# Output phase: SBUF order of the merge-stage buffers and how their first use is ordered against the sample memory phase's stores

A Trainium2 kernel in raw Bass, reviewed for correctness before it was run.

## The reference

~~~python
import math, functools
import jax, jax.numpy as jnp
from jax import lax
import numpy as np
D_MODEL = 1024
BATCH = 1
SEQ = 2048
DEPTH = 1
DEC_BATCH = 8
DEC_SEQ = 4
PAST_LEN = 8192
PAGE_SIZE = 128
PLE_DIM = 256
EPS = 1e-6
A_HEADS = 4
A_DQK = 128
A_DV = 256
A_QK = A_HEADS * A_DQK
A_WIDTH = A_HEADS * A_DV
CONV_W = 4
CHUNK = 64
FORGET_BIAS = 3.0
B_HEADS = 8
B_KV = 2
B_HD = 128
B_WIDTH = B_HEADS * B_HD
IDX_HEADS = 8
IDX_DIM = 64
TOPK_MAX = 256
Q_BLOCK = 128
IN_SPLITS = (
    ('a_q', A_QK), ('a_k', A_QK), ('a_v', A_WIDTH), ('a_i', A_HEADS), ('a_f', A_HEADS),
    ('a_o', A_WIDTH), ('a_z', A_WIDTH),
    ('b_q', B_WIDTH), ('b_k', B_KV * B_HD), ('b_v', B_KV * B_HD), ('b_iq', IDX_HEADS * IDX_DIM),
    ('b_ik', IDX_DIM), ('b_iw', IDX_HEADS), ('b_z', B_WIDTH),
    ('g_a', D_MODEL), ('g_b', D_MODEL),
)
IN_COLS = sum(n for _, n in IN_SPLITS)
kernel_name = 'hybrid_mlstm_dsa_parallel_decode_step'
def rmsnorm(x, g):
    xf = x.astype(jnp.float32)
    y = xf * lax.rsqrt(jnp.mean(xf * xf, axis=-1, keepdims=True) + EPS)
    return (y * g.astype(jnp.float32)).astype(x.dtype)
def split_cols(h):
    names = [nm for nm, _ in IN_SPLITS]
    cuts = np.cumsum([n for _, n in IN_SPLITS])[:-1].tolist()
    return dict(zip(names, jnp.split(h, cuts, axis=-1)))
def causal_conv(u, buf, w, b):
    T = u.shape[1]
    up = jnp.concatenate([buf.astype(u.dtype), u], axis=1)
    y = b + w[0] * up[:, 0:T]
    for j in range(1, CONV_W):
        y = y + w[j] * up[:, j:j + T]
    return jax.nn.silu(y), up[:, up.shape[1] - (CONV_W - 1):]
def mlstm_chunkwise(q, k, v, i_pre, f_pre, C0, n0, m0, chunk):
    f32 = jnp.float32
    B, T, H, _ = q.shape
    nc = T // chunk
    def to_chunks(a):
        a = a.astype(f32).reshape((B, nc, chunk) + a.shape[2:])
        return jnp.moveaxis(jnp.moveaxis(a, 3, 2), 1, 0)
    xs = (to_chunks(q), to_chunks(k), to_chunks(v), to_chunks(i_pre),
          to_chunks(jax.nn.log_sigmoid(f_pre.astype(f32))))
    causal = jnp.tril(jnp.ones((chunk, chunk), dtype=bool))
    def step(carry, blk):
        C, n, m = carry
        qb, kb, vb, ib, lfb = blk
        b = jnp.cumsum(lfb, axis=-1)
        inter = b + m[..., None]
        logd = jnp.where(causal, b[..., :, None] - b[..., None, :] + ib[..., None, :], -jnp.inf)
        m_t = jnp.maximum(inter, jnp.max(logd, axis=-1))
        dmat = jnp.exp(logd - m_t[..., None])
        w_inter = jnp.exp(inter - m_t)
        s = jnp.einsum('bhtd,bhsd->bhts', qb, kb) * dmat
        num = jnp.einsum('bhts,bhsv->bhtv', s, vb) + w_inter[..., None] * jnp.einsum('bhvd,bhtd->bhtv', C, qb)
        den = jnp.sum(s, axis=-1) + w_inter * jnp.einsum('bhd,bhtd->bht', n, qb)
        h = num / jnp.maximum(jnp.abs(den), jnp.exp(-m_t))[..., None]
        m_new = m_t[..., -1]
        w_prev = jnp.exp(b[..., -1] + m - m_new)
        w_s = jnp.exp(b[..., -1:] - b + ib - m_new[..., None])
        C_new = w_prev[..., None, None] * C + jnp.einsum('bhs,bhsv,bhsd->bhvd', w_s, vb, kb)
        n_new = w_prev[..., None] * n + jnp.einsum('bhs,bhsd->bhd', w_s, kb)
        return (C_new, n_new, m_new), h
    (C, n, m), h = lax.scan(step, (C0.astype(f32), n0.astype(f32), m0.astype(f32)), xs)
    h = jnp.moveaxis(jnp.moveaxis(h, 0, 1), 2, 3).reshape(B, T, H, v.shape[-1])
    return h, C, n, m
def mlstm_branch(parts, conv_buf, C0, n0, m0, chunk, conv_w, conv_b, if_bias, norm_a):
    B, T, _ = parts['a_q'].shape
    qk, conv_new = causal_conv(jnp.concatenate([parts['a_q'], parts['a_k']], axis=-1), conv_buf, conv_w, conv_b)
    q = qk[..., :A_QK].reshape(B, T, A_HEADS, A_DQK) * (A_DQK ** -0.5)
    k = qk[..., A_QK:].reshape(B, T, A_HEADS, A_DQK)
    v = parts['a_v'].reshape(B, T, A_HEADS, A_DV)
    i_pre = parts['a_i'] + if_bias[:A_HEADS]
    f_pre = parts['a_f'] + if_bias[A_HEADS:]
    h, C, n, m = mlstm_chunkwise(q, k, v, i_pre, f_pre, C0, n0, m0, chunk)
    h = h * lax.rsqrt(jnp.mean(h * h, axis=-1, keepdims=True) + EPS)
    h = (h.reshape(B, T, A_WIDTH) * norm_a.astype(jnp.float32)).astype(parts['a_v'].dtype)
    y = jax.nn.sigmoid(parts['a_o']) * h * jax.nn.silu(parts['a_z'])
    return y, (C, n, m, conv_new)
def indexer_scores(iq, iw, ik, visible):
    r = jax.nn.relu(jnp.einsum('bthd,bsd->bths', iq.astype(jnp.float32), ik.astype(jnp.float32)) * (IDX_DIM ** -0.5))
    sc = jnp.einsum('bths,bth->bts', r, iw.astype(jnp.float32) * (IDX_HEADS ** -0.5))
    return jnp.where(visible[None], sc, -jnp.inf)
def sparse_attend(q, k_sel, v_sel, valid):
    s = jnp.einsum('btngd,btknd->btngk', q.astype(jnp.float32), k_sel.astype(jnp.float32)) * (B_HD ** -0.5)
    s = jnp.where(valid[:, :, None, None, :], s, -jnp.inf)
    p = jax.nn.softmax(s, axis=-1)
    return jnp.einsum('btngk,btknd->btngd', p, v_sel.astype(jnp.float32))
def dsa_prompt(q, k, v, iq, iw, ik):
    B, S = q.shape[:2]
    topk = min(TOPK_MAX, S // 4)
    nb = S // Q_BLOCK
    key_pos = jnp.arange(S)
    bidx = jnp.arange(B)[:, None, None]
    def blk(a):
        return jnp.moveaxis(a.reshape((B, nb, Q_BLOCK) + a.shape[2:]), 1, 0)
    def one(xs):
        qb, iqb, iwb, t0 = xs
        qpos = t0 + jnp.arange(Q_BLOCK)
        visible = key_pos[None, :] <= qpos[:, None]
        _, sel = lax.top_k(indexer_scores(iqb, iwb, ik, visible), topk)
        valid = sel <= qpos[None, :, None]
        return sparse_attend(qb, k[bidx, sel], v[bidx, sel], valid)
    o = lax.map(one, (blk(q), blk(iq), blk(iw), jnp.arange(nb) * Q_BLOCK))
    return jnp.moveaxis(o, 0, 1).reshape(B, S, B_WIDTH)
def dsa_sample(q, k, v, iq, iw, ik, cache_k, cache_v, cache_ik, page_table):
    B, T = q.shape[:2]
    L = PAST_LEN + T
    topk = min(TOPK_MAX, L // 4)
    ik_past = cache_ik[page_table].reshape(B, PAST_LEN, IDX_DIM).astype(ik.dtype)
    ik_all = jnp.concatenate([ik_past, ik], axis=1)
    qpos = PAST_LEN + jnp.arange(T)
    visible = jnp.arange(L)[None, :] <= qpos[:, None]
    _, sel = lax.top_k(indexer_scores(iq, iw, ik_all, visible), topk)
    valid = sel <= qpos[None, :, None]
    in_past = (sel < PAST_LEN)[..., None, None]
    bidx = jnp.arange(B)[:, None, None]
    ps = jnp.minimum(sel, PAST_LEN - 1)
    phys = page_table[bidx, ps // PAGE_SIZE]
    off = ps % PAGE_SIZE
    ns = jnp.clip(sel - PAST_LEN, 0, T - 1)
    ks = jnp.where(in_past, cache_k[phys, off].astype(k.dtype), k[bidx, ns])
    vs = jnp.where(in_past, cache_v[phys, off].astype(v.dtype), v[bidx, ns])
    return sparse_attend(q, ks, vs, valid).reshape(B, T, B_WIDTH)
def trunk_layer(x, pe, conv_buf, C0, n0, m0, chunk, attend_fn, w_in, conv_w, conv_b, if_bias, norm_a,
                w_a_proj, w_b_proj, w_out, norm_pre, norm_post, w_ple, w_ple_gate):
    B, T, _ = x.shape
    xn = rmsnorm(x, norm_pre)
    parts = split_cols(xn @ w_in)
    ya, (C, n, m, conv_new) = mlstm_branch(parts, conv_buf, C0, n0, m0, chunk, conv_w, conv_b, if_bias, norm_a)
    q = parts['b_q'].reshape(B, T, B_KV, B_HEADS // B_KV, B_HD)
    k = parts['b_k'].reshape(B, T, B_KV, B_HD)
    v = parts['b_v'].reshape(B, T, B_KV, B_HD)
    iq = parts['b_iq'].reshape(B, T, IDX_HEADS, IDX_DIM)
    ik = parts['b_ik']
    yb = attend_fn(q, k, v, iq, parts['b_iw'], ik).astype(x.dtype) * jax.nn.silu(parts['b_z'])
    merged = jax.nn.sigmoid(parts['g_a']) * (ya @ w_a_proj) + jax.nn.sigmoid(parts['g_b']) * (yb @ w_b_proj)
    x = x + rmsnorm(merged @ w_out, norm_post)
    x = x + (pe @ w_ple) * jax.nn.sigmoid(x @ w_ple_gate)
    return x, (k, v, ik, C, n, m, conv_new)
def setup_inputs(seed: int = 0) -> dict:
    key = jax.random.key(seed)
    ks = jax.random.split(key, 24)
    n_pages = PAST_LEN // PAGE_SIZE
    n_pool = (DEC_BATCH * n_pages * 5) // 4
    nrm = jax.random.normal
    f32 = jnp.float32
    page_table = jax.random.permutation(ks[0], n_pool)[:DEC_BATCH * n_pages].reshape(DEC_BATCH, n_pages).astype(jnp.int32)
    if_bias = jnp.concatenate([0.1 * nrm(ks[1], (DEPTH, A_HEADS), f32),
                               FORGET_BIAS + 0.1 * nrm(ks[2], (DEPTH, A_HEADS), f32)], axis=-1)
    return {
        'x_prompt': nrm(ks[3], (BATCH, SEQ, D_MODEL), f32),
        'x_sample': nrm(ks[4], (DEC_BATCH, DEC_SEQ, D_MODEL), f32),
        'cache_k': nrm(ks[5], (DEPTH, n_pool, PAGE_SIZE, B_KV, B_HD), f32),
        'cache_v': nrm(ks[6], (DEPTH, n_pool, PAGE_SIZE, B_KV, B_HD), f32),
        'cache_idx_k': nrm(ks[7], (DEPTH, n_pool, PAGE_SIZE, IDX_DIM), f32),
        'page_table': page_table,
        'state_C': 0.5 * nrm(ks[8], (DEPTH, DEC_BATCH, A_HEADS, A_DV, A_DQK), f32),
        'state_n': nrm(ks[9], (DEPTH, DEC_BATCH, A_HEADS, A_DQK), f32),
        'state_m': nrm(ks[10], (DEPTH, DEC_BATCH, A_HEADS), f32),
        'state_conv': nrm(ks[11], (DEPTH, DEC_BATCH, CONV_W - 1, 2 * A_QK), f32),
        'p_prompt': nrm(ks[12], (DEPTH, BATCH, SEQ, PLE_DIM), f32),
        'p_sample': nrm(ks[13], (DEPTH, DEC_BATCH, DEC_SEQ, PLE_DIM), f32),
        'w_in': nrm(ks[14], (DEPTH, D_MODEL, IN_COLS), f32) * D_MODEL ** -0.5,
        'conv_w': nrm(ks[15], (DEPTH, CONV_W, 2 * A_QK), f32) * CONV_W ** -0.5,
        'conv_b': 0.01 * nrm(ks[16], (DEPTH, 2 * A_QK), f32),
        'if_bias': if_bias,
        'norm_a': 1.0 + 0.01 * nrm(ks[17], (DEPTH, A_WIDTH), f32),
        'w_a_proj': nrm(ks[18], (DEPTH, A_WIDTH, D_MODEL), f32) * A_WIDTH ** -0.5,
        'w_b_proj': nrm(ks[19], (DEPTH, B_WIDTH, D_MODEL), f32) * B_WIDTH ** -0.5,
        'w_out': nrm(ks[20], (DEPTH, D_MODEL, D_MODEL), f32) * D_MODEL ** -0.5,
        'norm_pre': 1.0 + 0.01 * nrm(ks[21], (DEPTH, D_MODEL), f32),
        'norm_post': 1.0 + 0.01 * nrm(ks[22], (DEPTH, D_MODEL), f32),
        'w_ple': nrm(ks[23], (DEPTH, PLE_DIM, D_MODEL), f32) * PLE_DIM ** -0.5,
        'w_ple_gate': nrm(jax.random.fold_in(key, 99), (DEPTH, D_MODEL, D_MODEL), f32) * D_MODEL ** -0.5,
    }
def reference(x_prompt, x_sample, cache_k, cache_v, cache_idx_k, page_table, state_C, state_n, state_m, state_conv,
              p_prompt, p_sample, w_in, conv_w, conv_b, if_bias, norm_a, w_a_proj, w_b_proj, w_out,
              norm_pre, norm_post, w_ple, w_ple_gate):
    f32 = jnp.float32
    B, T = x_prompt.shape[:2]
    Ts = x_sample.shape[1]
    yp, ys = x_prompt, x_sample
    sp_list, ss_list = [], []
    for i in range(DEPTH):
        w = (w_in[i], conv_w[i], conv_b[i], if_bias[i], norm_a[i], w_a_proj[i], w_b_proj[i], w_out[i],
             norm_pre[i], norm_post[i], w_ple[i], w_ple_gate[i])
        zero_conv = jnp.zeros((B, CONV_W - 1, 2 * A_QK), x_prompt.dtype)
        zC = jnp.zeros((B, A_HEADS, A_DV, A_DQK), f32)
        zn = jnp.zeros((B, A_HEADS, A_DQK), f32)
        zm = jnp.zeros((B, A_HEADS), f32)
        yp, sp = trunk_layer(yp, p_prompt[i], zero_conv, zC, zn, zm, math.gcd(T, CHUNK), dsa_prompt, *w)
        attend_s = functools.partial(dsa_sample, cache_k=cache_k[i], cache_v=cache_v[i],
                                     cache_ik=cache_idx_k[i], page_table=page_table)
        ys, ss = trunk_layer(ys, p_sample[i], state_conv[i], state_C[i], state_n[i], state_m[i],
                             math.gcd(Ts, CHUNK), attend_s, *w)
        sp_list.append(sp)
        ss_list.append(ss)
    def stk(lst, j):
        return jnp.stack([s[j] for s in lst])
    return (yp, ys,
            stk(sp_list, 0), stk(sp_list, 1), stk(sp_list, 2), stk(sp_list, 3), stk(sp_list, 4), stk(sp_list, 5), stk(sp_list, 6),
            stk(ss_list, 0), stk(ss_list, 1), stk(ss_list, 2), stk(ss_list, 3), stk(ss_list, 4), stk(ss_list, 5), stk(ss_list, 6))
_drawn_inputs = setup_inputs
def setup_inputs(seed=0):
    import zlib
    import numpy as np
    out = dict(_drawn_inputs(seed))
    spreads = {}
    factors = {'conv_b': 12.979,
     'norm_a': 200.0,
     'norm_pre': 2.72,
     'norm_post': 200.0,
     'cache_k': 3.892,
     'cache_v': 3.922,
     'cache_idx_k': 3.805,
     'p_prompt': 3.676,
     'p_sample': 3.66,
     'w_ple': 3.605,
     'w_ple_gate': 5.246}
    for name, (base, spread) in spreads.items():
        noise = np.random.default_rng([zlib.crc32(name.encode()), seed]).standard_normal(out[name].shape)
        drawn = base * np.exp(spread * noise) if base else spread * noise
        out[name] = __import__('jax').numpy.asarray(drawn.astype(out[name].dtype))
    for name, factor in factors.items():
        out[name] = (out[name] * factor).astype(out[name].dtype)
    return out
~~~

## The kernel before

This version failed with a data race:

~~~text
RaceCondition: Single-core race (core 0)
WRITE(out_yin0) without proper synchronization with prior op READ(sm_ya) that updates sample_memory_stored to 176, but this WRITE only waited on sample_memory_stored >= 0 since its last clear or decrement (362 increments before that are not counted). Both are SDMA packets (numbered per (queue, engine) ring, over the whole run, in the order their producers registered them): prior is packets on HWDGE queue of SP (qSPDynamicHW) engines 0,1,2,3,4,5,6,7,8,9,10,11,12,13,14,15 (#425 on engine 0); current is packets on HWDGE queue of SP (qSPDynamicHW) engines 0,1,2,3,4,5,6,7,8,9,10,11,12,13,14,15 (#42 [cut]
Prior Instruction I-22246 :  SP DMACopy wait:S[sample_memory_vector_steps]>=35 out=[dt.float32@y_scr_set+2097152:[[1024, 32], [1, 1024]]] in=[dt.float32@sm_ya_set:[[1024, 32], [1, 1024]]] queue=qSPDynamicHW mode=Copy oob_is_err=True cce_op=AluOpType.bypass single_packet=False ant_dge_precooked=True  update:S[sample_memory_stored]+=16
Current Instruction I-22879 :  SP DMACopy out=[dt.float32@out_yin0_set:[[1024, 128], [1, 1024]]] in=[dt.float32@y_scr_set:[[1024, 128], [1, 1024]]] queue=qSPDynamicHW mode=Copy oob_is_err=True cce_op=AluOpType.bypass single_packet=False ant_dge_precooked=True  update:S[output_y_loaded0]+=16
~~~

Parts that the change does not touch are left out, as marked.

~~~python
import math
from contextlib import ExitStack
import concourse.bass as bass
from concourse import mybir
F32 = mybir.dt.float32
BF16 = mybir.dt.bfloat16
I32 = mybir.dt.int32
U32 = mybir.dt.uint32
ALU = mybir.AluOpType
ACT = mybir.ActivationFunctionType
AX_X = mybir.AxisListType.X
P = 128
D = 1024
KT = D // P
SEQ = 2048
NB = SEQ // P
DB, DT = 8, 4
SR = DB * DT
ROWS = SEQ + SR
NT = NB + 1
G = 5
GW = ROWS // G
EPS = 1e-6
AH, DQK, DV = 4, 128, 256
BH, KV, HD = 8, 2, 128
IH, ID = 8, 64
TOPK = 256
PAST = 8192
PAGE = 128
PAGES = PAST // PAGE
POOL = 640
PLE = 256
NEG = -1e30
TAKEN = -3.0e38
HIDDEN = -3.2e38
C_AV, C_AI, C_AO, C_AZ = 1024, 2048, 2056, 3080
C_BQ, C_BK, C_IQ, C_IK = 4104, 5128, 5640, 6152
C_BZ, C_GA = 6224, 7248
COLS = 9296
CH = 512
ROW_CHUNKS = [C_BK, C_AV, C_AV + CH]
ROW_UNITS = NT * len(ROW_CHUNKS)
TURN_PAIRS = [C_AO + 256 * n for n in range(4)] + [C_AZ + 256 * n for n in range(4)] + \
    [C_BZ + 256 * n for n in range(4)] + [C_GA + 256 * n for n in range(8)]
R_AV, R_BKV = 0, 2 * CH
RCOLS = CH * len(ROW_CHUNKS)
G_AO, G_AZ, G_BZ, G_GA, G_GB, G_ALL = 0, 8, 16, 24, 32, 40
T_CONV, T_BQ, T_BK, T_IQ, T_ALL = 0, 8, 16, 18, 22
SMALL_END, AF_AT, SMALL = ID + 4 + IH, 96, 100
def tile_rows(n):
    return SR if isinstance(n, int) and n == NB else P
def phase_semaphores(nc, ctx, phase, adopted=()):
# ... lines 53 to 57 left out
    def sem(name):
        taken.append(nc.alloc_semaphore(f"{phase}_{name}"))
        return taken[-1]
    return sem
XTS = 4
# ... lines 63 to 82 left out
def transposed_projection_phase(nc, c, d):
    with ExitStack() as ctx:
        sb = lambda name, shape, dt=F32: ctx.enter_context(nc.sbuf_tensor(name, shape, dt))
# ... lines 86 to 109 left out
        pg = ctx.enter_context(nc.psum_tensor("pg", [P, G, 512], F32))
        pt = ctx.enter_context(nc.psum_tensor("pt", [P, 3, 512], F32))
# ... lines 112 to 125 left out
        STEPS = 10
        NP_CONV = 4
        NCONV, NWHOLE = 2 * NP_CONV, 2 * (NP_CONV + 2)
        later = turned_pairs()
        ITEMS = 2 * len(later)
        AT = G * NWHOLE
# ... lines 132 to 142 left out
        pair_stored, last_stored = [[nc.alloc_semaphore(f"turned_{n}_stored{p}") for p in range(2)] for n in ("pair", "last")]
# ... lines 144 to 422 left out
        def _(act):
# ... lines 424 to 450 left out
            LEAD = 3
# ... lines 452 to 644 left out
SETS = 2 * len(TURN_PAIRS)
RING = 4
# ... lines 647 to 673 left out
def row_projection_and_topk_phase(nc, c, d):
    with ExitStack() as ctx:
        sb = lambda name, shape, dt=F32: ctx.enter_context(nc.sbuf_tensor(name, shape, dt))
# ... lines 677 to 701 left out
        pr = ctx.enter_context(nc.psum_tensor("pr", [P, 4, 512], F32))
        pi = ctx.enter_context(nc.psum_tensor("pi", [P, 2, 2, 512], F32))
# ... lines 704 to 708 left out
        turn_stored, last_stored = [nc.alloc_semaphore(f"gate_turn_stored{p}") for p in range(2)], nc.alloc_semaphore("gate_last_stored")
# ... lines 710 to 720 left out
        ROW_AT = (R_BKV, R_AV, R_AV + CH)
        NPAIR = len(TURN_PAIRS)
# ... lines 723 to 1021 left out
AHEAD = 3
# ... lines 1023 to 1037 left out
FIRST_SAMPLE_STEP = 12
FIRST_KEYS = 4
# ... lines 1040 to 1089 left out
def prompt_mixing_phase(nc, c, d, first, load_first, inputs, load_inputs, load_memory, early):
    with ExitStack() as ctx:
        sb = lambda name, shape, dt=F32: ctx.enter_context(nc.sbuf_tensor("mix_" + name, shape, dt))
        gates_stored = c["gates_stored"]
        sem = phase_semaphores(nc, ctx, "prompt_mixing", gates_stored)
        ps = lambda name, shape: ctx.enter_context(nc.psum_tensor("mix_" + name, shape, F32))
# ... lines 1096 to 1111 left out
        KS = 4
        WIN = 2 * P - 4
# ... lines 1114 to 1124 left out
        VW = 4
# ... lines 1126 to 1152 left out
        ya_ready, ya_stored = sem("ya_ready"), nc.alloc_semaphore("prompt_ya_stored")
        oT_stored = [nc.alloc_semaphore(f"prompt_oT_stored{p}") for p in range(2)]
# ... lines 1155 to 1164 left out
        last_t, last_out, last_stored = sem("last_t"), sem("last_out"), nc.alloc_semaphore("prompt_state_stored")
        c["mixed_stored"] = [(ya_stored, 16 * NB), (oT_stored[0], 16 * NB), (oT_stored[1], 16 * NB), (last_stored, 32)]
        SCALE = float(HD) ** -0.5
# ... lines 1168 to 1680 left out
GATHERS = DB // 2
SEG_PAGES = PAGES // 4
SEG_PAST = SEG_PAGES * PAGE
SEG = SEG_PAST + DT
def sample_index_operands(nc, ctx):
    o = {}
    for name, shape, dt in (("pages0", [P, PAGE * ID], F32), ("pages1", [P, PAGE * ID], F32), ("ptab", [P, GATHERS], I32),
                            ("iqd", [P, DB, 2, IH, DT], F32), ("w2", [P, GATHERS, 2, 32], F32), ("ik", [ID, SR], F32)):
        o[name] = ctx.enter_context(nc.sbuf_tensor("si_" + name, shape, dt))
# ... lines 1690 to 1697 left out
def sample_index_projection_phase(nc, c, d, o):
    with ExitStack() as ctx:
        sb = lambda name, shape, dt=F32: ctx.enter_context(nc.sbuf_tensor("sp_" + name, shape, dt))
        sem = phase_semaphores(nc, ctx, "sample_index_projection")
        NC = C_IK + 72 - C_IQ
# ... lines 1703 to 1713 left out
        px = ctx.enter_context(nc.psum_tensor("sp_px", [P, KT, SR], F32))
        pq = ctx.enter_context(nc.psum_tensor("sp_pq", [P, 5, SR], F32))
        pw = ctx.enter_context(nc.psum_tensor("sp_pw", [SR, IH], F32))
        pwc = ctx.enter_context(nc.psum_tensor("sp_pwc", [P, GATHERS], F32))
# ... lines 1718 to 1817 left out
def sample_index_phase(nc, c, d, o):
    with ExitStack() as ctx:
        sb = lambda name, shape, dt=F32: ctx.enter_context(nc.sbuf_tensor("si_" + name, shape, dt))
        sem = phase_semaphores(nc, ctx, "sample_index")
        ps = lambda name, shape: ctx.enter_context(nc.psum_tensor("si_" + name, shape, F32))
# ... lines 1823 to 1840 left out
        NG = PAGE // 2 // 8
# ... lines 1842 to 1976 left out
ONE = 64
# ... lines 1978 to 2087 left out
MEMORY_INPUTS = 16 * (4 + 2 * DB)
def sample_memory_inputs(nc, c, d, ctx):
    sb = lambda name, shape, dt=F32: ctx.enter_context(nc.sbuf_tensor("sm_" + name, shape, dt))
    sem = phase_semaphores(nc, ctx, "sample_memory_inputs")
    C = sb("C", [P, DB, AH, 2, P])
# ... lines 2093 to 2113 left out
def sample_memory_phase(nc, c, d, inputs, early):
    with ExitStack() as ctx:
        sb = lambda name, shape, dt=F32: ctx.enter_context(nc.sbuf_tensor("sm_" + name, shape, dt))
        mixed_stored = c["mixed_stored"]
        sem = phase_semaphores(nc, ctx, "sample_memory", [done for done, _ in mixed_stored])
        ps = lambda name, shape: ctx.enter_context(nc.psum_tensor("sm_" + name, shape, F32))
# ... lines 2120 to 2150 left out
        stored = nc.alloc_semaphore("sample_memory_stored")
        c["memory_stored"] = stored, 16 * (3 + 2 * AH)
        g = Steps(sem("pool_steps"), "qz0", "fut0", "fut1", "fut2", "ones")
        v = Steps(sem("vector_steps"), "last", "bm", "qz", "m", "b", "g", "row", "gl", "wi0", "em0", "ws0", "wpr0",
# ... lines 2155 to 2391 left out
                if u >= 2:
                    pe.wait_ge(upd_done, u - 1)
                nc.tensor.matmul(update_bank[u % 2][:, :], vr[:, hh, x * P:(x + 1) * P], kwz[:, 4 * half:4 * half + 4, hh, :],
                                 start=True, stop=True).then_inc(upd_mm, 1)
            turn(0)
            for n in range(AH * DB):
                hh, b = n // DB, n % DB
                if n + 1 < AH * DB:
                    turn(n + 1)
                pe.wait_ge(c_out, n + 1)
                pe.wait_ge(v.sem, v["qz"])
                nc.tensor.matmul(pi[0:SR, hh // 2, (hh % 2) * DV:(hh % 2 + 1) * DV], qz[:, hh, b, :],
                                 cT[n % 2][:, :, :].rearrange("p x e -> p (x e)"),
                                 start=b == 0, stop=b == DB - 1).then_inc(c_used, 1)
                for at, piece in ((1, gate_rows), (2, last_rows), (4, decays), (6, spread), (8, intra)):
                    if n == at:
                        piece()
                if n >= DB + 1 and n % 2:
                    update((n - DB - 1) // 2)
            for u in range(12, 16):
                update(u)
            pe.wait_ge(v.sem, v["n0"])
            nc.tensor.matmul(pi[0:DB, 0, :], bm[:, :], kq[:, 0, :, :].rearrange("p h e -> p (h e)"), start=True, stop=True
                             ).then_inc(t.sem, t.step("n8"))
def first_weights(nc, c, d, ctx):
    sem = phase_semaphores(nc, ctx, "first_weights")
    w1 = ctx.enter_context(nc.sbuf_tensor("out_w1", [P, KT, D], F32))
    wb_loaded = sem("wb_loaded")
    def load(sp):
        sp.dma_start(w1[:, :, :], d["w_b_proj"].rearrange("a (k p) n -> (a p) k n", p=P)).then_inc(wb_loaded, 16)
    return (w1, wb_loaded), load
def first_operands(early):
    return early[:, 0:KT * GW].rearrange("p (k e) -> p k e", k=KT), \
        early[:, KT * GW:KT * GW + KT // 2 * GW].rearrange("p (k e) -> p k e", k=KT // 2)
PIECES = 4
HALVES = 2 * G
UNITS = KT * HALVES
def turn_piece(t):
    g, i = divmod(t, PIECES)
    lo = g * GW + i * P
    return g, lo, min(P, (g + 1) * GW - lo), i * P
def merge_events():
    events = []
    for g in range(G):
        for m in range(KT):
            events.append(("unit", KT * 2 * g + m))
            if m in (1, 3, 5, 6):
                events.append(("turn", PIECES * g + (1, 3, 5, 6).index(m)))
        for m in range(KT):
            events.append(("unit", KT * (2 * g + 1) + m))
            if m in (1, 2, 4, 5) and g + 1 < G:
                events.append(("gate", g, m // 4, 1 - m % 2 if m < 4 else m % 2))
    return events
PAIRS = NB // 2
PW = 2 * P
BANKS = 8
def last_group(q):
    return (PW * (q + 1) - 1) // GW
def product_entries():
    entries = [("O", 0, j) for j in range(7)]
    for q in range(PAIRS):
        o = [("O", q + 1, j) for j in range(7)] if q + 1 < PAIRS else []
        turn = [("X", q, j) for j in range(4)]
        ple = [("L", q - 1, j) for j in range(4)] if q else []
        rows = [("E", q, 0)]
        if q == 0:
            entries += o[0:5] + turn + o[5:7] + rows
        elif o:
            entries += o[0:1] + turn[0:2] + o[1:2] + turn[2:4] + o[2:3]
            for j in range(4):
                entries += ple[j:j + 1] + o[3 + j:4 + j]
            entries += rows
            if q == 2:
                entries += [("sample_out", 0, 0), ("sample_rows", 0, 0)]
            if q == 4:
                entries.append(("sample_turn", 0, 0))
        else:
            entries += turn + ple + rows + [("sample_gate", 0, 0)]
        entries += [("G", q, j) for j in range(7)]
        if q == 2:
            entries.append(("sample_sum", 0, 0))
        if q + 1 == PAIRS:
            entries.append(("sample_ple", 0, 0))
    return entries + [("L", PAIRS - 1, j) for j in range(4)]
def evacuations(entry):
    kind, _, j = entry
    if kind in ("O", "G"):
        return ("dve", 2 if j == 3 else 1) if j else ("act", 1)
    if kind == "X":
        return ("act", "dve")[j % 2], 1
    return ("dve" if kind in ("L", "sample_ple") else "act"), 1
def output_phase(nc, c, d, first, early):
    with ExitStack() as ctx:
        sb = lambda name, shape, dt=F32: ctx.enter_context(nc.sbuf_tensor("out_" + name, shape, dt))
        sem = phase_semaphores(nc, ctx, "output", [c["memory_stored"][0]])
        w1, wb_loaded = first
        na = sb("na", [P, KT])
        yb, zb = first_operands(early)
        w2 = sb("w2", [P, KT, D])
        tw, tg = (sb(n, [P, 3, KT // 2, 512]) for n in ("tw", "tg"))
        with ExitStack() as stage:
            sbs = lambda name, shape: stage.enter_context(nc.sbuf_tensor("out_" + name, shape, F32))
            yin = [sbs(f"yin{p}", [P, D]) for p in range(2)]
            gy = [sbs(f"gy{p}", [P, KT, P]) for p in range(2)]
            go = [sbs(f"go{p}", [P, KT, P]) for p in range(2)]
            zs = sbs("zs", [P, KT, P])
            yT0 = sbs("yT0", [P, KT, GW])
            gm = [sbs(f"gm{p}", [P, GW]) for p in range(4)]
            part = [sbs(f"part{p}", [P, GW]) for p in range(2)]
            mg = sbs("mg", [P, KT, GW])
            yT = [yb, yT0]
        mt = [sb(f"mt{p}", [P, KT, PW]) for p in range(2)]
        wp = sb("wp", [P, PLE // P, D])
        npost = sb("npost", [P, D])
        first_o = sb("o", [P, 2, D])
        xT = sb("xT", [P, KT, PW])
        junk = sb("junk", [P, D], BF16)
        x = [sb(f"x{p}", [P, 2, D]) for p in range(2)]
        later_o = sb("later_o", [P, 2, D])
        os = sb("os", [P, PLE])
        xTs = sb("xTs", [P, 2, P])
        st = sb("st", [P, 3, 2])
        sst = sb("sst", [P, 3])
        gate_rows = first_o
        out_rows = [first_o] + [later_o] * (PAIRS - 1)
        at = [0]
        def late(*shape):
            n = math.prod(shape)
            t = early[:, at[0]:at[0] + n]
            at[0] += n
            return t.rearrange("p (a b) -> p a b", b=shape[-1]) if len(shape) == 2 else t
        so, sg = (late(3 * KT // 2, P).rearrange("p (s k) e -> p s k e", s=3) for _ in range(2))
        peT, pe_in = late(2, PW), late(2, PLE)
        xs, mts, npost_s, gsum = late(PLE), late(KT, SR), late(PLE), late(P)
        peTs, pe_s = mts[:, 0:2, :], xTs[0:SR, :, :].rearrange("p a b -> p (a b)")
        U = [ctx.enter_context(nc.psum_tensor(f"out_u{j}", [P, 2, 512], F32)) for j in range(4)]
        y_loaded, gy_loaded, go_loaded = ([sem(f"{n}_loaded{p}") for p in range(2)] for n in ("y", "gy", "go"))
        yb_loaded, zb_loaded, z_mult, z_sig, yb_ready = (sem(n) for n in ("yb_loaded", "zb_loaded", "z_mult", "z_sig", "yb_ready"))
        gm_loaded = [sem(f"gm_loaded{p}") for p in range(4)]
        wa_loaded, wo_loaded, wg_loaded, wp_loaded, npost_loaded = (
            sem(n + "_loaded") for n in ("wa", "wo", "wg", "wp", "npost"))
        turned, yT_ready, prod_mm, evac, gate_step, added = (
            sem(n) for n in ("turned", "yT_ready", "prod_mm", "evac", "gate_step", "added"))
        wa_scaled, zs_ready, go_ready, gm_ready = (sem(n) for n in ("wa_scaled", "zs_ready", "go_ready", "gm_ready"))
        merged_stored = [sem(f"merged_stored{m}") for m in range(KT)]
        mt_loaded, x_loaded, x_stored = ([sem(f"{n}{p}") for p in range(2)] for n in ("mt_loaded", "x_loaded", "x_stored"))
        pe_loaded, sample_loaded, sample_stored = sem("pe_loaded"), sem("sample_loaded"), sem("sample_stored")
        entry_mm, evac_act, evac_dve = sem("entry_mm"), sem("evac_act"), sem("evac_dve")
        tw_step, tg_step, so_step, sg_step = sem("tw_step"), sem("tg_step"), sem("so_step"), sem("sg_step")
        sq_ready, rms_ready, norm_step, x1_ready = sem("sq_ready"), sem("rms_ready"), sem("norm_step"), sem("x1_ready")
        sig_ready, y_ready, sum_ready = sem("sig_ready"), sem("y_ready"), sem("sum_ready")
        sample_sq, sample_step = sem("sample_sq"), sem("sample_step")
        events = merge_events()
        TURNS = PIECES * G
        entries = product_entries()
        number = {e: v for v, e in enumerate(entries)}
        count = {"act": 0, "dve": 0}
        freed = {}
        for e in entries:
            engine, n = evacuations(e)
            count[engine] += n
            freed[e] = (evac_act if engine == "act" else evac_dve), count[engine]
        def bank(v):
            return U[v % BANKS // 2][:, v % 2, :]
        def done(*e):
            return number[e] + 1
        def wait_freed(eng, *e):
            eng.wait_ge(*freed[e])
        w_blocks = lambda w: (w[:, 0:4, 0:512], w[:, 0:4, 512:D], w[:, 4:8, 0:512], w[:, 4:8, 512:D])
        block = ctx.enter_context(nc.Block())
        @block.sync
        def _(sp):
            def load_piece(t):
                _, lo, w, _ = turn_piece(t)
                s = t % 2
                if t >= 2:
                    sp.wait_ge(turned, t - 1)
                sp.dma_start(yin[s][0:w, :], d["y"][lo:lo + w, :]).then_inc(y_loaded[s], 16)
                if t >= 2:
                    sp.wait_ge(yT_ready, 2 * (t - 1))
                for dst, src, done in ((gy, G_AZ, gy_loaded), (go, G_AO, go_loaded)):
                    sp.dma_start(dst[s][:, :, 0:w], d["gt"][src:src + KT, :, lo:lo + w].rearrange("k p s -> p k s")
                                 ).then_inc(done[s], 16)
            def load_yb(g):
                sp.wait_ge(prod_mm, KT * (2 * g - 1))
                sp.dma_start(yb, d["ybt"][:, :, g * GW:(g + 1) * GW].rearrange("k p s -> p k s")
                             ).then_inc(yb_loaded, 16)
            def load_zb(g, half):
                if g > 1 or half:
                    sp.wait_ge(yb_ready, 2 * (g - 1) + half)
                lo = G_BZ + KT // 2 * half
                sp.dma_start(zb, d["gt"][lo:lo + KT // 2, :, g * GW:(g + 1) * GW].rearrange("k p s -> p k s")
                             ).then_inc(zb_loaded, 16)
            load_piece(0)
            load_piece(1)
            sp.wait_ge(*c["memory_stored"])
            sp.dma_start(w2[:, :, :], d["w_a_proj"].rearrange("a (k p) n -> (a p) k n", p=P)).then_inc(wa_loaded, 16)
            sp.dma_start(na[:, :], d["norm_a"].rearrange("a (t p) -> (a p) t", p=P)).then_inc(wa_loaded, 16)
            for g in range(G):
                for t in range(PIECES * g + 2, min(PIECES * (g + 1) + 2, TURNS)):
                    load_piece(t)
                if g + 1 < G:
                    load_yb(g + 1)
                    load_zb(g + 1, 0)
                    load_zb(g + 1, 1)
            sp.wait_ge(prod_mm, UNITS - KT)
            sp.dma_start(w1[:, :, :], d["w_out"].rearrange("a (k p) n -> (a p) k n", p=P)).then_inc(wo_loaded, 16)
            def load_merged(q):
                for m in range(KT):
# ... lines 2601 to 2839 left out
            def merge_gate(e):
                act.wait_ge(gm_loaded[e % 4], 16 * (e // 4 + 1))
                nc.scalar.activation(gm[e % 4][:, :], gm[e % 4][:, :], ACT.Sigmoid).then_inc(gm_ready, 1)
            def piece_gates(t):
                w, s = turn_piece(t)[2], t % 2
                if t >= 1:
                    act.wait_ge(gate_step, 2 * t - 1)
                act.wait_ge(gy_loaded[s], 16 * (t // 2 + 1))
                nc.scalar.activation(zs[:, :, 0:w], gy[s][:, :, 0:w], ACT.Sigmoid).then_inc(zs_ready, 1)
                act.wait_ge(go_loaded[s], 16 * (t // 2 + 1))
                nc.scalar.activation(go[s][:, :, 0:w], go[s][:, :, 0:w], ACT.Sigmoid).then_inc(go_ready, 1)
            for e in range(4):
                load_gate(e)
            for m in range(3):
                merge_gate(m)
            piece_gates(0)
            for kind, e, *half in events:
                if kind == "turn":
                    if (e + 1) % PIECES:
                        piece_gates(e + 1)
                elif kind == "gate":
                    if half[1] == 0:
                        act.wait_ge(z_mult, 2 * e + half[0] + 1)
                        nc.scalar.activation(zb, zb, ACT.Sigmoid).then_inc(z_sig, 1)
                else:
                    if e + 3 < UNITS:
                        merge_gate(e + 3)
                    if e + 4 < UNITS:
                        act.wait_ge(evac, e + 1)
                        load_gate(e + 4)
                    g, m = divmod(e, 2 * KT)
                    if e == 3:
                        act.wait_ge(wa_loaded, 32)
                        for k in range(KT):
                            nc.scalar.activation(w2[:, k, :], w2[:, k, :], ACT.Copy, scale=na[:, k:k + 1]).then_inc(wa_scaled, 1)
                    if m == 2 * KT - 2 and g + 1 < G:
                        piece_gates(PIECES * (g + 1))
            def statistics(q):
                for i in range(2):
                    wait_freed(act, "O", q, 5 + i)
                    if q:
                        act.wait_ge(norm_step, 3 * q - 2)
                    nc.scalar.activation(junk[:, :], out_rows[q][:, i, :], ACT.Square, accum_out=st[:, 0, i:i + 1]).then_inc(sq_ready, 1)
                    act.wait_ge(sq_ready, 2 * q + i + 1)
                nc.scalar.activation(st[:, 1, :], st[:, 0, :], ACT.Sqrt, scale=1.0 / D, bias=c["eps"][:, 0:1]
                                     ).then_inc(rms_ready, 1)
            for v, (kind, q, j) in enumerate(entries):
                src = bank(v)
                if evacuations((kind, q, j))[0] == "act":
                    act.wait_ge(entry_mm, v + 1)
                    if kind == "O":
                        if q > 1:
                            act.wait_ge(x1_ready, 2 * q)
                        if q == 1:
                            for m in range(KT):
                                act.wait_ge(merged_stored[m], 16 * G)
                        ins = nc.scalar.copy(out_rows[q][:, 0, 0:512], src)
                    elif kind == "G":
                        act.wait_ge(*((y_ready, 2 * q) if q else (x1_ready, 2)))
                        ins = nc.scalar.copy(gate_rows[:, 0, 0:512], src)
                    elif kind == "X":
                        i, h = divmod(j, 2)
                        ins = nc.scalar.copy(xT[:, 4 * h:4 * h + 4, i * P:(i + 1) * P], src.rearrange("p (k q) -> p k q", k=4))
                    elif kind == "E":
                        if q:
                            act.wait_ge(entry_mm, done("L", q - 1, 3))
                        ins = nc.scalar.copy(peT, src.rearrange("p (k q) -> p k q", k=2))
                    elif kind == "sample_out":
                        ins = nc.scalar.copy(os[:, :], src[:, 0:PLE])
                    elif kind == "sample_rows":
                        act.wait_ge(entry_mm, done("sample_out", 0, 0))
                        ins = nc.scalar.copy(peTs, src[:, 0:2 * SR].rearrange("p (k q) -> p k q", k=2))
                    elif kind == "sample_sum":
                        ins = nc.scalar.activation(sst[:, 1:2], src[:, 0:1], ACT.Sqrt, scale=1.0 / D, bias=c["eps"][:, 0:1])
                    elif kind == "sample_turn":
                        ins = nc.scalar.copy(xTs[:, :, :], src[:, 0:PLE].rearrange("p (k q) -> p k q", k=2))
                    else:
                        act.wait_ge(sample_step, 3)
                        ins = nc.scalar.activation(os[:, :], src[:, 0:PLE], ACT.Sigmoid)
                    ins.then_inc(evac_act, 1)
                if kind == "sample_rows":
                    wait_freed(act, "sample_out", 0, 0)
                    nc.scalar.activation(junk[:, 0:PLE], os[:, :], ACT.Square, accum_out=sst[:, 0:1]).then_inc(sample_sq, 1)
                if (kind, j) == ("O", 6):
                    statistics(q)
                if (kind, j) == ("G", 6):
                    for i in range(2):
                        wait_freed(act, "G", q, 5 + i)
                        nc.scalar.activation(gate_rows[:, i, :], gate_rows[:, i, :], ACT.Sigmoid).then_inc(sig_ready, 1)
        @block.vector
        def _(dve):
            w11, w12, w21, w22 = w_blocks(w1)
            def out_weight_sum(n):
                dve.wait_ge(wo_loaded, 16)
                if n in (1, 3):
                    dve.wait_ge(tw_step, n - n // 2)
                dst, a, b = ((tw[:, 0, :, :], w12, w11), (tw[:, 1, :, :], w22, tw[:, 0, :, :]), (w12, w22, w12),
                             (tw[:, 2, :, :], tw[:, 1, :, :], w21))[n]
                nc.vector.tensor_tensor(dst, a, b, ALU.subtract).then_inc(tw_step, 1)
            for kind, e, *half in events:
                if kind == "turn":
                    g, _, w, off = turn_piece(e)
                    dve.wait_ge(turned, e + 1)
                    dve.wait_ge(gate_step, 2 * (e + 1))
                    if g:
                        dve.wait_ge(prod_mm, 2 * KT * g)
                    for hf in range(2):
                        ks = slice(4 * hf, 4 * hf + 4)
                        nc.vector.tensor_tensor(yT0[:, ks, off:off + w],
                                                U[2 + e % 2][:, hf, :].rearrange("p (k s) -> p k s", k=4)[:, :, 0:w],
                                                gy[e % 2][:, ks, 0:w], ALU.mult).then_inc(yT_ready, 1)
                elif kind == "gate":
                    hf, second = half
                    y = yb[:, 4 * hf:4 * hf + 4, :]
                    if second:
                        dve.wait_ge(z_sig, 2 * e + hf + 1)
                    else:
                        dve.wait_ge(yb_loaded, 16 * (e + 1))
                        dve.wait_ge(zb_loaded, 16 * (2 * e + hf + 1))
                    nc.vector.tensor_tensor(y, y, zb, ALU.mult).then_inc(yb_ready if second else z_mult, 1)
                else:
                    q, m = divmod(e, KT)
                    g, branch = divmod(q, 2)
                    dve.wait_ge(prod_mm, e + 1)
                    dve.wait_ge(gm_ready, e + 1)
                    v = KT * g + m
                    if branch and v >= 2:
                        dve.wait_ge(added, v - 1)
                    if g and not branch:
                        dve.wait_ge(merged_stored[m], 16 * g)
                    dst = part[m % 2][:, :] if branch else mg[:, m, :]
                    nc.vector.tensor_tensor(dst, U[e % 4 // 2][:, e % 2, 0:GW], gm[e % 4][:, :], ALU.mult).then_inc(evac, 1)
                    if e >= UNITS - 4:
                        out_weight_sum(e - (UNITS - 4))
            ident = lambda c4: c["ident"][:, SR * c4:SR * c4 + SR]
            nc.vector.tensor_tensor(gsum[:, 0:SR], ident(0), ident(1), ALU.add).then_inc(sum_ready, 1)
            nc.vector.tensor_tensor(gsum[:, SR:2 * SR], ident(2), ident(3), ALU.add).then_inc(sum_ready, 1)
            dve.wait_ge(sum_ready, 2)
            for c4 in (2, 3):
                nc.vector.tensor_tensor(gsum[:, SR * c4:SR * c4 + SR], gsum[:, 0:SR], gsum[:, SR:2 * SR], ALU.add
                                        ).then_inc(sum_ready, 1)
            dve.wait_ge(sum_ready, 4)
            for c4 in (0, 1):
                nc.vector.tensor_copy(gsum[:, SR * c4:SR * c4 + SR], gsum[:, 2 * SR:3 * SR]).then_inc(sum_ready, 1)
            dve.wait_ge(npost_loaded, 16)
            def scaled(q, i):
                if i == 0:
                    dve.wait_ge(rms_ready, q + 1)
                    nc.vector.reciprocal(st[:, 2, :], st[:, 1, :]).then_inc(norm_step, 1)
                    dve.wait_ge(norm_step, 3 * q + 1)
                nc.vector.scalar_tensor_tensor(out_rows[q][:, i, :], out_rows[q][:, i, :], st[:, 2, i:i + 1], npost[:, :], ALU.mult, ALU.mult
                                               ).then_inc(norm_step, 1)
            def residual(q, i):
                dve.wait_ge(x_loaded[q % 2], 16 * (q // 2 + 1))
                dve.wait_ge(norm_step, 3 * q + 2 + i)
                nc.vector.tensor_tensor(x[q % 2][:, i, :], x[q % 2][:, i, :], out_rows[q][:, i, :], ALU.add).then_inc(x1_ready, 1)
            def combine(t, src, kind, q, j):
                c11, c12, c21, c22 = t[:, 0, 0:512], t[:, 0, 512:D], t[:, 1, 0:512], t[:, 1, 512:D]
                wait_freed(dve, kind, q, 0 if j in (1, 4) else j - 1 if j < 6 else 5)
                dst, a, b, op = ((c12, src, c11, ALU.add), (c21, src, c12, ALU.add), (c22, src, c21, ALU.add),
                                 (c11, src, c11, ALU.add), (c12, src, c12, ALU.add), (c21, c21, src, ALU.subtract))[j - 1]
                nc.vector.tensor_tensor(dst, a, b, op).then_inc(evac_dve, 1)
                if j == 3:
                    nc.vector.tensor_tensor(c12, src, c12, ALU.add).then_inc(evac_dve, 1)
            for v, (kind, q, j) in enumerate(entries):
                src = bank(v)
                if evacuations((kind, q, j))[0] == "dve":
                    dve.wait_ge(entry_mm, v + 1)
                    if kind == "O":
                        combine(out_rows[q], src, kind, q, j)
                    elif kind == "G":
                        combine(gate_rows, src, kind, q, j)
                    elif kind == "X":
                        i, h = divmod(j, 2)
                        nc.vector.tensor_copy(xT[:, 4 * h:4 * h + 4, i * P:(i + 1) * P],
                                              src.rearrange("p (k q) -> p k q", k=4)).then_inc(evac_dve, 1)
                    elif kind == "L":
                        i, h = divmod(j, 2)
                        half = gate_rows[:, i, h * 512:(h + 1) * 512]
                        dve.wait_ge(sig_ready, 2 * q + i + 1)
                        nc.vector.tensor_tensor(half, src, half, ALU.mult).then_inc(evac_dve, 1)
                        if h:
                            wait_freed(dve, "L", q, j)
                            nc.vector.tensor_tensor(x[q % 2][:, i, :], x[q % 2][:, i, :], gate_rows[:, i, :], ALU.add).then_inc(y_ready, 1)
                    else:
                        wait_freed(dve, "sample_gate", 0, 0)
                        nc.vector.tensor_tensor(os[:, :], src[:, 0:PLE], os[:, :], ALU.mult).then_inc(evac_dve, 1)
                        wait_freed(dve, kind, q, j)
                        nc.vector.tensor_tensor(xs, xs, os[:, :], ALU.add).then_inc(sample_step, 2)
                if (kind, q) == ("O", 1) and j in (1, 2):
                    scaled(0, j - 1)
                if (kind, q) == ("O", 1) and j in (3, 4):
                    residual(0, j - 3)
                if kind == "G" and q + 1 < PAIRS and j in (1, 2):
                    scaled(q + 1, j - 1)
                if kind == "G" and q + 1 < PAIRS and j in (3, 4):
                    residual(q + 1, j - 3)
                if (kind, q, j) == ("G", 3, 5):
                    wait_freed(dve, "sample_sum", 0, 0)
                    nc.vector.reciprocal(sst[:, 2:3], sst[:, 1:2]).then_inc(sample_step, 1)
                    dve.wait_ge(sample_loaded, 16 * 10)
                    dve.wait_ge(sample_step, 1)
                    nc.vector.scalar_tensor_tensor(os[:, :], os[:, :], sst[:, 2:3], npost_s, ALU.mult, ALU.mult
                                                   ).then_inc(sample_step, 1)
                    dve.wait_ge(sample_step, 2)
                    nc.vector.tensor_tensor(xs, xs, os[:, :], ALU.add).then_inc(sample_step, 1)
def allocate(nc, d):
    t = lambda name, shape, dt=F32: nc.dram_tensor(name, shape, dt, kind="Internal").ap()
# ... lines 3048 to 3058 left out
def program(nc, d):
    allocate(nc, d)
    with ExitStack() as top:
        top.enter_context(nc.allow_non_contiguous_dma(reason="a few small vectors are loaded by column"))
        c = {}
        def sb(name, shape, dt=F32):
            c[name] = top.enter_context(nc.sbuf_tensor(name, shape, dt))
# ... lines 3066 to 3069 left out
        with ExitStack() as proj:
            def sbp(name, shape, dt=F32):
                c[name] = proj.enter_context(nc.sbuf_tensor(name, shape, dt))
# ... lines 3073 to 3081 left out
            with ExitStack() as turned:
                c["wt"] = [turned.enter_context(nc.sbuf_tensor(f"wt{p}", [P, KT, P], F32)) for p in range(2)]
                c["us"] = turned.enter_context(nc.sbuf_tensor("us", [P, KT, DB, 7], F32))
                transposed_projection_phase(nc, c, d)
            row_projection_and_topk_phase(nc, c, d)
        def sbt(name, shape, dt=F32, ctx=top):
            c[name] = ctx.enter_context(nc.sbuf_tensor(name, shape, dt))
# ... lines 3089 to 3092 left out
        early = top.enter_context(nc.sbuf_tensor("early", [P, KT * GW + KT // 2 * GW], F32))
# ... lines 3094 to 3103 left out
INS = ["x_prompt", "x_sample", "cache_k", "cache_v", "cache_idx_k", "page_table", "state_C", "state_n", "state_m",
       "state_conv", "p_prompt", "p_sample", "w_in", "conv_w", "conv_b", "if_bias", "norm_a", "w_a_proj",
       "w_b_proj", "w_out", "norm_pre", "norm_post", "w_ple", "w_ple_gate"]
OUTS = [("y_prompt", (1, SEQ, D)), ("y_sample", (DB, DT, D)),
# ... lines 3108 to 3113 left out
def kernel(**inputs):
# ... lines 3115 to 3120 left out
    for name in INS:
        a = _np.ascontiguousarray(inputs[name])
        arrays[f"in_{name}"] = a
        d[name] = nc.dram_tensor(f"in_{name}", a.shape, _mybir.dt.from_np(a.dtype), kind="ExternalInput").ap()
    for name, shape in OUTS:
        d[name] = nc.dram_tensor(f"out_{name}", shape, F32, kind="ExternalOutput").ap()
# ... lines 3127 to 3130 left out
~~~

## The change

The output phase should start fetching its first pieces of `y` and the gates while the sample memory phase's last stores are still draining. The stage buffers are re-ordered so that `yT0`, which only the Vector engine writes and only once the first piece has been turned, takes the addresses that `sm_ya` still occupies. `yin`, `gy` and `go` move up past that region, so their early loads need no wait. The Vector engine now waits for `c["memory_stored"]` before its first write to `yT0`.

~~~diff
--- before.py
+++ after.py
@@ -2490,13 +2490,13 @@
         w2 = sb("w2", [P, KT, D])
         tw, tg = (sb(n, [P, 3, KT // 2, 512]) for n in ("tw", "tg"))
         with ExitStack() as stage:
             sbs = lambda name, shape: stage.enter_context(nc.sbuf_tensor("out_" + name, shape, F32))
+            yT0 = sbs("yT0", [P, KT, GW])
             yin = [sbs(f"yin{p}", [P, D]) for p in range(2)]
             gy = [sbs(f"gy{p}", [P, KT, P]) for p in range(2)]
             go = [sbs(f"go{p}", [P, KT, P]) for p in range(2)]
             zs = sbs("zs", [P, KT, P])
-            yT0 = sbs("yT0", [P, KT, GW])
             gm = [sbs(f"gm{p}", [P, GW]) for p in range(4)]
             part = [sbs(f"part{p}", [P, GW]) for p in range(2)]
             mg = sbs("mg", [P, KT, GW])
             yT = [yb, yT0]
@@ -2938,8 +2938,10 @@
                 nc.vector.tensor_tensor(dst, a, b, ALU.subtract).then_inc(tw_step, 1)
             for kind, e, *half in events:
                 if kind == "turn":
                     g, _, w, off = turn_piece(e)
+                    if e == 0:
+                        dve.wait_ge(*c["memory_stored"])
                     dve.wait_ge(turned, e + 1)
                     dve.wait_ge(gate_step, 2 * (e + 1))
                     if g:
                         dve.wait_ge(prod_mm, 2 * KT * g)
~~~

## The check

The check is the build for the chip, then a run in the instruction-level simulator with its race detector on. The run must end, and the outputs must be finite and agree with the reference within bounds. The ways it can end:

A. it passes
B. a data race: two accesses to the same memory (SBUF, PSUM or DRAM) that nothing orders, a PSUM bank conflict among them
C. a semaphore race: a wait that different increments can meet, or an increment or clear that is not ordered with a wait and can change what the wait sees
D. deadlock or hang: instructions wait on each other for ever, whether the build finds the cycle, the simulator stops, or the run times out
E. NaN or inf turns up in an output or on the way
F. wrong values: finite, but they differ from the reference by more than the check allows
G. a read of memory that was never written or still holds another tile's data, or an access out of bounds
H. the build refuses the kernel: no space, an operand or instruction that the hardware rules do not allow, or a check of the builder such as low-precision accumulation
I. the chip stops the program with an error

## The review, before the run

**The reported race.** `ya` is the last of 3 + 2·AH = 11 stores, and 16·11 = 176 is both the value in the message and the new wait. Only the `turn` branch on DVE writes `yT0`. Turn 0 comes first, so the wait covers every later write in program order. The stores were issued in the previous phase, so the wait cannot deadlock. As the Trainium skill's DMA page says, only the full count shows that a transfer is done, and 176 is the full count. This part is closed.

**New addresses (bytes per partition from the stage start).**
- GW = 2080/5 = 416, so `yT0` takes 8·416·4 = 13312.
- Before: `yin` 0–8192, `gy` 8192–16384, `go` 16384–24576, `zs` 24576–28672, `yT0` 28672–41984.
- After: `yT0` 0–13312, `yin` 13312–21504, `gy` –29696, `go` –37888, `zs` –41984. `gm`, `part` and `mg` do not move.

`sm_ya` is 4096 bytes wide and overlapped the old `yin0`, so it ends below 8192. The new `yin0` at 13312 clears it. The sources of the other memory stores (C, n, m) are not shown. C is allocated first among the memory inputs and probably lies under `w2`, whose load follows `sp.wait_ge(*c["memory_stored"])`. A small residual risk remains for n and m.

**Second overlay, the place of least trust.** `stage` closes before `mt`, `wp`, `npost`, `first_o` and the rest are allocated, so those reuse the same bytes within one Block, with no barrier between.
- `mt0` is 8·256·4 = 8192 bytes: 0–8192. `mt1` is 8192–16384, `wp` –24576, `npost` –28672.
- The old order matched exactly: `mt0` on `yin`, `mt1` on `gy`, `wp` on `go`, `npost` on `zs`. These are all buffers that die with the last turn. `yT0` lay under `first_o` and `xT`, which ACT and DVE write only after `entry_mm`.
- Now `mt0` lies wholly on `yT0`, and `mt1` covers the tail of `yT0` plus most of `yin0`.

UNITS = 80, and units 72–79 are the last group's second branch, whose operand is `yT[1] = yT0`. SP passes `sp.wait_ge(prod_mm, UNITS - KT)`, which is 72, loads `w1`, and then defines `load_merged`. At 72 the PE has finished all turns, so `yin` was free and an `mt0` load was legal in the old layout. In the new layout PE still has eight units reading `yT0`.

A `merged_stored` wait does not close this. `last_group(0)` is 255//416 = 0, so pair 0 needs only group 0, stored long before.

The body of `load_merged` and its calls are not shown, and a wait for `prod_mm >= 80` there would save it. The shown code points the other way:
- `out_weight_sum` runs during the last four units.
- `so` reuses `yb`, which is free at 72.
- `first_o` exists so that pair 0 can run while `mg` is still being stored.

The products are meant to start right after unit 79, which wants `mt0` prefetched during units 72–79. Then the `mt0` DMA write and the PE reads of `yT0` have nothing between them.

`wp` and `npost` have moved onto `yin` and `gy` as well. DVE reads `gy` until `yT_ready`, so a wait chosen for `go` or `zs` may also be too early.

**Checked and found safe.**
- `first_o` and `xT` now cover the tail of `gy1`, `go`, `zs` and parts of `gm`. They are written after `entry_mm`, behind the PE's last unit, which itself followed `yT_ready` and `gate_step`.
- `load_piece` reuse waits (`turned`, `yT_ready`) name the same buffers as before.
- Sample rows 2048–2079 of `d["y"]` are read only in piece 19, after SP's memory wait.
- `yT0` columns are fully written: 128+128+128+32 = 416.
- Total space, PSUM banks, operand shapes and numerics are unchanged.

Chances: A 0.24, B 0.67, C 0.01, D 0.01, E 0.01, F 0.03, G 0.01, H 0.01, I 0.01.

Forecast: B.

## The result

The version failed with a data race.

~~~text
RaceCondition: Single-core race (core 0)
WRITE(out_mt0) without proper synchronization with prior op READ(out_yT0) which is PE instruction #7117, but this WRITE is only synchronized with PE instructions through #7108. The current op is SDMA packets on HWDGE queue of SP (qSPDynamicHW) engines 0,1,2,3,4,5,6,7,8,9,10,11,12,13,14,15 (#501 on engine 0).
Prior Instruction I-24435 :  PE Matmult wait:S[output_evac]>=70 out=[dt.float32@out_u0_set+512:[[1024, 128], [1, 416]]] in=[dt.float32@out_yT0_set:[[3328, 128], [1, 416]], dt.float32@out_w2_set+128:[[8192, 128], [1, 128]]] start_tensor_calc=True stop_tensor_calc=False tile_size=(128, 128) tile_position=(0, 0) 
Current Instruction I-23012 :  SP DMACopy wait:S[output_merged_stored7]>=16 out=[dt.float32@out_mt0_set:[[2048, 128], [256, 8], [1, 256]]] in=[dt.float32@mt_scr_set:[[2080, 128], [266240, 8], [1, 256]]] queue=qSPDynamicHW mode=Copy oob_is_err=True cce_op=AluOpType.bypass single_packet=False ant_dge_precooked=True  update:S[output_mt_loaded0]+=16
~~~

## The repair

A later version passed the same check. Against the failing version:

~~~diff
--- before.py
+++ after.py
@@ -2485,23 +2485,23 @@
         sb = lambda name, shape, dt=F32: ctx.enter_context(nc.sbuf_tensor("out_" + name, shape, dt))
         sem = phase_semaphores(nc, ctx, "output", [c["memory_stored"][0]])
         w1, wb_loaded = first
         na = sb("na", [P, KT])
         yb, zb = first_operands(early)
         w2 = sb("w2", [P, KT, D])
         tw, tg = (sb(n, [P, 3, KT // 2, 512]) for n in ("tw", "tg"))
         with ExitStack() as stage:
             sbs = lambda name, shape: stage.enter_context(nc.sbuf_tensor("out_" + name, shape, F32))
-            yT0 = sbs("yT0", [P, KT, GW])
+            zs = sbs("zs", [P, KT, P])
             yin = [sbs(f"yin{p}", [P, D]) for p in range(2)]
             gy = [sbs(f"gy{p}", [P, KT, P]) for p in range(2)]
             go = [sbs(f"go{p}", [P, KT, P]) for p in range(2)]
-            zs = sbs("zs", [P, KT, P])
+            yT0 = sbs("yT0", [P, KT, GW])
             gm = [sbs(f"gm{p}", [P, GW]) for p in range(4)]
             part = [sbs(f"part{p}", [P, GW]) for p in range(2)]
             mg = sbs("mg", [P, KT, GW])
             yT = [yb, yT0]
         mt = [sb(f"mt{p}", [P, KT, PW]) for p in range(2)]
         wp = sb("wp", [P, PLE // P, D])
         npost = sb("npost", [P, D])
         first_o = sb("o", [P, 2, D])
         xT = sb("xT", [P, KT, PW])
@@ -2846,18 +2846,19 @@
                     act.wait_ge(gate_step, 2 * t - 1)
                 act.wait_ge(gy_loaded[s], 16 * (t // 2 + 1))
                 nc.scalar.activation(zs[:, :, 0:w], gy[s][:, :, 0:w], ACT.Sigmoid).then_inc(zs_ready, 1)
                 act.wait_ge(go_loaded[s], 16 * (t // 2 + 1))
                 nc.scalar.activation(go[s][:, :, 0:w], go[s][:, :, 0:w], ACT.Sigmoid).then_inc(go_ready, 1)
             for e in range(4):
                 load_gate(e)
             for m in range(3):
                 merge_gate(m)
+            act.wait_ge(*c["memory_stored"])
             piece_gates(0)
             for kind, e, *half in events:
                 if kind == "turn":
                     if (e + 1) % PIECES:
                         piece_gates(e + 1)
                 elif kind == "gate":
                     if half[1] == 0:
                         act.wait_ge(z_mult, 2 * e + half[0] + 1)
                         nc.scalar.activation(zb, zb, ACT.Sigmoid).then_inc(z_sig, 1)
@@ -2933,20 +2934,18 @@
                 dve.wait_ge(wo_loaded, 16)
                 if n in (1, 3):
                     dve.wait_ge(tw_step, n - n // 2)
                 dst, a, b = ((tw[:, 0, :, :], w12, w11), (tw[:, 1, :, :], w22, tw[:, 0, :, :]), (w12, w22, w12),
                              (tw[:, 2, :, :], tw[:, 1, :, :], w21))[n]
                 nc.vector.tensor_tensor(dst, a, b, ALU.subtract).then_inc(tw_step, 1)
             for kind, e, *half in events:
                 if kind == "turn":
                     g, _, w, off = turn_piece(e)
-                    if e == 0:
-                        dve.wait_ge(*c["memory_stored"])
                     dve.wait_ge(turned, e + 1)
                     dve.wait_ge(gate_step, 2 * (e + 1))
                     if g:
                         dve.wait_ge(prod_mm, 2 * KT * g)
                     for hf in range(2):
                         ks = slice(4 * hf, 4 * hf + 4)
                         nc.vector.tensor_tensor(yT0[:, ks, off:off + w],
                                                 U[2 + e % 2][:, hf, :].rearrange("p (k s) -> p k s", k=4)[:, :, 0:w],
                                                 gy[e % 2][:, ks, 0:w], ALU.mult).then_inc(yT_ready, 1)
~~~

## Which parts matter

Each of these was run through the same check:

- only the part of the repair at lines 2855 to 2855 (from `piece_gates(0)`) of the failing version: failed with a data race, as before
- only the part of the repair at lines 2942 to 2943 (from `if e == 0:`) of the failing version: failed with a data race, as before
- the repair without its part at lines 2855 to 2855 (from `piece_gates(0)`) of the failing version: passed the check
- the repair without its part at lines 2942 to 2943 (from `if e == 0:`) of the failing version: passed the check

## Why

**The fault.** The change puts `yT0` first in the `stage` block, at bytes 0–13312 per partition. After `stage` closes, `mt = [sb(f"mt{p}", [P, KT, PW]) for p in range(2)]` takes the same addresses: `mt0` is 8·256·4 = 8192 bytes, at 0–8192, wholly inside `yT0`. Before the change those bytes held `yin`. `yT0` is read by the products of every group's second branch, and the last of these are units 72–79.

**How the message comes about.** The printed SP wait before the tail loads is `sp.wait_ge(prod_mm, UNITS - KT)`, which is 80 − 8 = 72. That suits the `w1` reload that follows it. The reported DMA itself waits for `S[output_merged_stored7]>=16`. This says that block m = 7 of group 0's merged rows is in DRAM, and pair 0 needs no later group, since `last_group(0)` is 255//416 = 0. It says nothing about late readers of the SBUF destination.

The prior operation is a matmul with `w2` offset 128, so k = 0 and m = 1, into the second bank of `out_u0`, waiting for `S[output_evac]>=70`. Unit 73 fits: 73 = 8·9 + 1, 73 % 4 = 1, and 73 − 3 = 70. If unit 72 issues eight matmuls and nothing else, they are #7109–7116, unit 73 begins at #7117, and #7108 is the last of unit 71. That is where `prod_mm` reaches 72. The write was ordered behind unit 71 while units 72–79 still read `yT0`. Why the report names unit 73 and not unit 72 is not settled.

**What removes it.** Of the repair's parts, the new buffer order does.
- It gives `zs` 0–4096, `yin` to 12288, `gy` to 20480, `go` to 28672 and `yT0` 28672–41984.
- `mt0` now lies on `zs` and `yin0`; `mt1` lies on `yin1` and `gy0`. All of these serve the turns and are not operands of units 72–79.
- `yT0` is again under `first_o` and `xT`. ACT and DVE fill those after `entry_mm`, from PE work that should follow unit 79 in program order (the PE's body is left out).

This is a cure: the early `mt0` prefetch no longer touches a live operand. Moving `yT0` back alone would restore the earlier layout, with `yin0` on `sm_ya`, which failed. Putting `zs` first shifts `yin0` up by 4096 bytes, the row width of `sm_ya`.

**What the partial runs decide.** The added `act.wait_ge(*c["memory_stored"])` alone, and the removal of the DVE wait alone, each left the race. Leaving out either of them still passed. So neither is needed for the check.

- The DVE wait lost its purpose once `yT0` left `sm_ya`.
- The ACT wait states directly that `zs` may overwrite `sm_ya`. One passing run had neither wait, so something else satisfied the checker about `zs`.
- A candidate is `act.wait_ge(gy_loaded[s], 16 * (t // 2 + 1))`. That load follows the `ya` store on the same SP queue, and both spread over all 16 engines. The evidence does not settle this, because line ranges that could hold other waits are left out.

**Other repairs.** Keeping the failing layout and waiting for `prod_mm >= UNITS` before the `mt0` load should also order this pair, at the cost of the prefetch (not run). Whether `wp` or `npost` would then have raced in that layout is not settled.

## On a chip

Harm is possible: the DMA could overwrite `yT0` while units 72–79 still read it, giving wrong merged rows in the last group with no error. The Trainium skill's "Trainium Architecture — The Big Picture" calls unsynchronised concurrent access to one memory a real hazard, and the message says that the write is synchronized with the PE only through #7108. Whether the timing would hit is not shown, since the `w1` load is issued earlier on the same queue.

## The review in hindsight

The forecast and its named place were right. The deciding step was to follow the re-ordering past the end of `stage`: "Now `mt0` lies wholly on `yT0`", joined with units 72–79 reading `yT0` behind a wait for only 72. It also predicted that a `merged_stored` wait would not help because `last_group(0)` is 0, and the message shows exactly that wait at 16. The body of `load_merged` was left out, and the review inferred the missing order from `out_weight_sum`, `so` and `first_o`.

The further suspicion about `wp` and `npost` was marked as doubtful, and no run decides it for the failing layout. The doubt about other memory stores under the early loads also stays unproven; the report names none.

## What to carry to other kernels

When a buffer moves inside a scoped allocation, list what reuses its new address after the scope closes as well as what held it before. For each new neighbour, compare the last access to the old buffer, on every engine, with the exact value the later writer waits for. A wait chosen for one buffer, here `prod_mm` at 72 for `w1`, or a wait about the source data, here `merged_stored`, does not by itself show that a different destination is free. Adding a wait at the moved buffer's first write does not protect its last read.
